# A change to a kernel

A Trainium2 kernel in raw Bass. Each change is traced through the code before it is run; then its result is given, and at the end why.

## The inputs

From the reference program:

~~~python
D_MODEL = 1024
BATCH = 1
SEQ = 512
DEPTH = 2
A_HEADS = 4
A_HEAD_DIM = 256
A_WIDTH = A_HEADS * A_HEAD_DIM
A_CHUNK = 64
CONV_WIDTH = 4
B_GROUPS = 4
B_GROUP_DIM = 256
B_WIDTH = B_GROUPS * B_GROUP_DIM
POOL_WINDOWS = (2, 4, 8, 16)
C_HEADS = 16
C_HEAD_DIM = 64
C_WIDTH = C_HEADS * C_HEAD_DIM
KV_RANK = 256
IDX_HEADS = 4
IDX_DIM = 64
TOP_K_MAX = 256
Q_BLOCK = 128
NUM_BUCKETS = 32
MAX_DISTANCE = 128
EPS = 1e-6
N_EVEN = (DEPTH + 1) // 2
N_ODD = DEPTH // 2
EVEN_SPLITS = (A_WIDTH, A_WIDTH, A_WIDTH, A_WIDTH, A_WIDTH, 2 * A_HEADS, B_WIDTH, B_WIDTH)
EVEN_IN = sum(EVEN_SPLITS)
ODD_SPLITS = (C_WIDTH, KV_RANK, IDX_HEADS * IDX_DIM, IDX_DIM, IDX_HEADS, C_WIDTH)
ODD_IN = sum(ODD_SPLITS)
N_MIXERS = 2
N_HEADS = 16
HEAD_DIM = 64
ATTN_WIDTH = N_HEADS * HEAD_DIM
A_KV_HEADS = 2
A_WINDOW = 128
B_KV_HEADS = 2
CMP_BLOCK = 32
CMP_STRIDE = 16
CMP_HIDDEN = 256
SEL_BLOCK = 64
SEL_TOPK = 16
SEL_LOCAL = 2
B_WINDOW = 512
REL_BUCKETS = 32
REL_MAX_DIST = 1024
def setup_inputs(seed=0):
    out = dict(first_inputs(seed))
    for name, value in second_inputs(seed + 1).items():
        if name != "x":
            out[name + "_2"] = value
    return out
def setup_inputs(seed=0):
    import zlib
    import numpy as np
    out = dict(_drawn_inputs(seed))
    spreads = {}
    factors = {'e_g_head': 5.278,
     'e_s_pool': 6.232,
     'o_norm': 4.941,
     'o_g_kv': 8.0,
     'o_g_q': 8.0,
     'o_g_k': 8.0,
     'attn_norm_2': 6.037,
     'a_b_qkv_2': 24.584,
     'a_sinks_2': 64.0,
     'a_b_o_2': 22.432,
     'b_cmp_pos_2': 200.0,
     'rel_table_2': 4.307,
     'ffn_norm_2': 8.0,
     'ffn_w_gu_2': 3.24,
     'ffn_w_down_2': 3.22,
     'b_w_in_2': 8.0,
     'b_cmp_w1_2': 8.0,
     'b_cmp_w2_2': 8.0,
     'b_w_o_2': 8.0}
    for name, (base, spread) in spreads.items():
        noise = np.random.default_rng([zlib.crc32(name.encode()), seed]).standard_normal(out[name].shape)
        drawn = base * np.exp(spread * noise) if base else spread * noise
        out[name] = jnp.asarray(drawn.astype(out[name].dtype))
    for name, factor in factors.items():
        out[name] = (out[name] * factor).astype(out[name].dtype)
    return out
~~~

## The kernel

This version passes the check below. Parts that the changes do not touch are left out, as marked.

~~~python
import math
from contextlib import ExitStack
import numpy as np
import concourse.bass as bass
from concourse import mybir
F32 = mybir.dt.float32
F32R = mybir.dt.float32r
ALU = mybir.AluOpType
ACT = mybir.ActivationFunctionType
AX_X = mybir.AxisListType.X
P = 128
SEQ = 512
DM = 1024
MT = DM // P
QT = SEQ // P
# ... lines 16 to 20 left out
HD = 64
NH = 16
TOPK = 128
DFF = 2816
NCMP = 31
# ... lines 26 to 31 left out
BIAS_L = 640
# ... lines 33 to 35 left out
SUM_BANK = 3
class Signal:
    def __init__(self, sem, base):
        self.sem = sem
        self.base = base
    def at(self, n):
        return n + self.base
    def advance(self, n):
        self.base += n
    def take(self, n):
        view = Signal(self.sem, self.base)
        self.base += n
        return view
class Stage:
    def on_sp(self, sp):
        pass
# ... lines 52 to 73 left out
    def __init__(self, slot, blocks, loads, need, units):
        self.slot, self.blocks, self.loads, self.need, self.units = slot, blocks, loads, need, units
class Dense(Stage):
    def __init__(self, k, name, x_hi, x_lo, steps, ready=None, readers=None, scale=None, beside=(), spread=None, evicted=None):
        self.k, self.name, self.x_hi, self.x_lo, self.steps = k, name, x_hi, x_lo, steps
        self.ready, self.scale, self.beside, self.spread, self.evicted = ready, scale, beside, spread, evicted
# ... lines 80 to 82 left out
        self.sizes, self.together, self.first, self.last = spec["sizes"], spec["together"], spec["first"], spec["last"]
# ... lines 84 to 90 left out
    def done(self, n=None, steps=None):
        k = self.k
        if n is None:
            n = self.tiles - 1
        before = k.tile_steps[self.tile0 + n][0]
        return CREDIT + before + (len(self.steps(n)) if steps is None else steps)
# ... lines 97 to 105 left out
        before, _, units = k.tile_steps[self.tile0 + n]
        summed, evac = k.sig("tile_summed"), k.sig("tile_steps")
        for i, (engine, step) in enumerate(self.steps(n)):
# ... lines 109 to 181 left out
    def __init__(self, k, added):
        self.k, self.added = k, added
        self.summed, self.var = k.sig("norm_summed").take(1), k.sig("norm_var").take(1)
        self.std, self.inv = k.sig("norm_std").take(1), k.sig("norm_inv").take(1)
# ... lines 186 to 201 left out
    def __init__(self, k, at):
        self.k, self.at = k, at
        self.made, self.added = k.sig("squares_made").take(MT), k.sig("squares_added").take(MT - 1)
# ... lines 205 to 207 left out
        k, evac = self.k, self.k.sig("tile_steps")
# ... lines 209 to 221 left out
    def __init__(self, k, n, src, hi, lo):
        self.k, self.n, self.src, self.hi, self.lo = k, n, src, hi, lo
        self.high, self.low = k.sig("x_high").take(n), k.sig("x_low").take(n)
# ... lines 225 to 235 left out
    def __init__(self, k, name, pairs, waits=()):
        self.k, self.pairs, self.waits = k, pairs, waits
        self.landed = k.sig(name).take(16 * len(pairs))
    def on_sp(self, sp):
        for dst, src in self.pairs:
            sp.dma_start(dst, src, allow_slow_non_contiguous=True).then_inc(self.landed.sem, 16)
    def wait(self, eng):
        eng.wait_ge(self.landed.sem, self.landed.at(16 * len(self.pairs)))
# ... lines 244 to 250 left out
    def __init__(self, k, xin, arrived):
        self.k, self.xin, self.arrived = k, xin, arrived
        self.turned, self.kept = k.sig("x_turned").take(MT), k.sig("x_kept").take(MT)
        self.high, self.low = k.sig("x_high").take(MT), k.sig("x_low").take(MT)
        self.made, self.added = k.sig("squares_made").take(MT), k.sig("squares_added").take(MT - 1)
# ... lines 256 to 303 left out
class BiasTables(Beside):
    def __init__(self, k, tab, hot, vec, inputs):
        self.k, self.tab, self.hot, self.vec, self.inputs = k, tab, hot, vec, inputs
        self.made, self.kept = k.sig("bias_made").take(3), k.sig("bias_kept").take(6)
# ... lines 308 to 318 left out
    def act(self, act, n):
# ... lines 320 to 326 left out
        if a == 2:
            act.wait_ge(self.kept.sem, self.kept.at(6))
            act.dma_start(k.d["s_bias"].rearrange("a h e -> h a e"), vec[:, :, :]).then_inc(k.sig("bias_spread").sem, 16)
class Pooling(Beside):
    def __init__(self, k, u, win, cnt, pooled, made, loads):
        self.k, self.u, self.win, self.cnt, self.pooled, self.made, self.loads = k, u, win, cnt, pooled, made, loads
    def pool(self, pool, n):
        if n == 0:
            pool.wait_ge(self.k.sig("tile_steps").sem, self.made)
            self.loads.wait(pool)
            self.k.pool(pool, self.u, self.win, self.cnt, self.pooled)
class Cut(Beside):
    def __init__(self, k, index, top):
        self.k, self.index, self.top = k, index, top
        self.found, self.marked = k.sig("idx_found").take(MT * 3), k.sig("idx_marked").take(MT * 3)
# ... lines 342 to 347 left out
            dve.wait_ge(found.sem, found.at(n * 3 + t))
            nc.vector.match_replace(index[t][:, :], top[:, t, :], index[t][:, :], CUT).then_inc(marked.sem, 1)
class Arrived(Stage):
    def __init__(self, loads):
        self.loads = loads
    def on_sp(self, sp):
        self.loads.wait(sp)
class After(Stage):
    def __init__(self, k, dense):
# ... lines 357 to 362 stand in the diff
        self.made = k.sig("window_bias").take(2)
    def on_dve(self, dve):
        self.loads.wait(dve)
        self.k.nc.vector.tensor_scalar(self.bqs, self.bq, -HD ** -0.5, None, ALU.mult).then_inc(self.made.sem, 1)
        self.k.nc.vector.tensor_scalar(self.sink, self.sink, -1.0, None, ALU.mult).then_inc(self.made.sem, 1)
    def on_act(self, act):
        act.wait_ge(self.made.sem, self.made.at(2))
class Latent(Stage):
    def __init__(self, k, ckv, gain, hi, lo):
        self.k, self.ckv, self.gain, self.hi, self.lo = k, ckv, gain, hi, lo
        self.squared, self.summed = k.sig("latent_squared").take(2), k.sig("latent_summed").take(1)
        self.root, self.scaled = k.sig("latent_root").take(3), k.sig("latent_scaled").take(2)
        self.high, self.low = k.sig("x_high").take(2), k.sig("x_low").take(2)
    def ready(self, pe, m):
        pe.wait_ge(self.low.sem, self.low.at(m + 1))
    def on_act(self, act):
# ... lines 379 to 383 left out
        for m in range(2):
            act.wait_ge(self.scaled.sem, self.scaled.at(m + 1))
            k.nc.scalar.activation(self.hi[:, m, :], self.ckv[:, m, :], ACT.Copy).then_inc(self.high.sem, 1)
    def on_pe(self, pe):
        k = self.k
        for m in range(2):
            pe.wait_ge(self.squared.sem, self.squared.at(m + 1))
            ins = k.nc.tensor.matmul(k.ps[SUM_BANK], k.ones[:, :], k.xtmp[:, m, :], start=(m == 0), stop=(m == 1))
# ... lines 392 to 407 left out
class Kernel:
# ... lines 409 to 412 left out
        self.banks = ctx.enter_context(nc.psum_tensor("banks", [P, 8, 512], F32))
        self.ps = [self.banks[:, i, :] for i in range(8)]
# ... lines 415 to 418 left out
        self.tile_steps = []
    def place(self, name, shape, dt, at):
        self.stage_n += 1
        return self.nc.alloc_sbuf_tensor_at(f"{name}_{self.stage_n}", shape, dt, offset=at)
    def sb(self, ctx, name, shape, dt=F32):
        at = self.room_used
# ... lines 425 to 430 left out
    def sig(self, name):
        if name not in self.signals:
            credit = CREDIT if name in CREDITED else 0
            self.signals[name] = Signal(self.ctx.enter_context(self.nc.semaphore(name)), credit)
        return self.signals[name]
    def block(self):
        return self.nc.Block(no_gpsimd_drain=True)
# ... lines 438 to 440 left out
            def _(sp):
                for stage in stages:
                    stage.on_sp(sp)
            @block.scalar
            def _(act):
                for stage in stages:
                    stage.on_act(act)
            @block.tensor
            def _(pe):
                for stage in stages:
                    stage.on_pe(pe)
            @block.vector
            def _(dve):
                for stage in stages:
                    stage.on_dve(dve)
            @block.gpsimd
            def _(pool):
                for stage in stages:
                    stage.on_pool(pool)
    def load(self, pairs):
        loads = Loads(self, "small_loads", pairs)
        with self.block() as block:
            @block.sync
            def _(sp):
                loads.on_sp(sp)
                loads.wait(sp)
    def turn(self, tiles, src, dst):
        nc, turned, kept = self.nc, self.sig("tile_turned"), self.sig("tile_kept")
        with self.block() as block:
            @block.tensor
            def _(pe):
                for m in range(tiles):
                    pe.wait_ge(kept.sem, kept.at(m - 1))
                    for t in range(4):
                        ins = nc.tensor.transpose(self.banks[:, m % 2, t * P:(t + 1) * P], src(m, t), self.ident[:, :])
                    ins.then_inc(turned.sem, 1)
            @block.vector
            def _(dve):
                for m in range(tiles):
                    dve.wait_ge(turned.sem, turned.at(m + 1))
                    nc.vector.tensor_copy(dst(m), self.ps[m % 2][:, :].rearrange("p (t c) -> p t c", t=4)).then_inc(kept.sem, 1)
        turned.advance(tiles)
        kept.advance(tiles)
    def norm_heads(self, x, heads, width, member, spread, gain, scaled_gain=None, scale=None):
# ... lines 485 to 494 left out
            def _(act):
                for m in range(MT):
                    act.wait_ge(summed.sem, summed.at(m - 1))
                    nc.scalar.activation(sq[:, m % 2, :], x[:, m, :], ACT.Square).then_inc(squared.sem, 1)
                act.wait_ge(root.sem, root.at(1))
                nc.scalar.activation(rs[:, 0, :], rs[:, 0, :], ACT.Sqrt).then_inc(root.sem, 1)
# ... lines 501 to 591 left out
        for to, src in chunk.loads:
# ... lines 593 to 610 left out
    def keep(self, dst, scale=None):
# ... lines 612 to 635 left out
        self.scale = lambda: RowScale(self, squares.all_added())
        self.stream_ready = lambda pe, m: pe.wait_ge(self.sig("tile_steps").sem, dense.done(m))
# ... lines 638 to 642 left out
        self.ident = tensor("ident", [P, P])
# ... lines 644 to 648 left out
        self.xs_at = self.room_used
# ... lines 650 to 660 left out
            def _(pool):
                for n in CREDITED:
                    pool.sem_inc(self.signals[n].sem, CREDIT)
                nc.gpsimd.memset(self.ones[:, :], 1.0).then_inc(started, 1)
                pool.wait_ge(started, 1)
# ... lines 666 to 729 left out
            def gate(n):
                return [("dve", lambda ps: nc.vector.tensor_tensor(tmp[:, n % 2, :], ps, rb, ALU.mult)),
                        ("act", lambda ps: nc.scalar.activation(tmp[:, n % 2, :], tmp[:, n % 2, :], ACT.Silu)),
                        ("dve", lambda ps: nc.vector.scalar_tensor_tensor(yb[:, n, :], yb[:, n, :], spool[:, n:n + 1],
                                                                          tmp[:, n % 2, :], ALU.mult, ALU.mult))]
            self.fuse(Dense(self, "e_zb", xh, xl, gate, spread=(0, (8, 8))))
            with ExitStack() as c2:
                vt = self.sb(c2, "vt", [P, QT, DM])
# ... lines 738 to 742 left out
                    gi = self.sb(c3, "gates", [4, 2, 512])
# ... lines 744 to 784 left out
            def _(dve):
                nc.vector.tensor_scalar(ap, ap, -1.0, None, ALU.mult).then_inc(negated.sem, 1)
    def clear(self, ap):
        nc, cleared = self.nc, self.sig("cleared")
        with self.block() as block:
            @block.vector
            def _(dve):
                nc.vector.memset(ap, 0.0).then_inc(cleared.sem, 1)
    def pool(self, pool, u, win, cnt, pooled):
        nc, step = self.nc, self.sig("pool_step")
# ... lines 795 to 813 left out
        nc, mixed, kept = self.nc, self.sig("pool_mixed"), self.sig("pool_kept")
# ... lines 815 to 826 left out
            def _(act):
                for m in range(MT):
                    act.wait_ge(mixed.sem, m + 1)
                    nc.scalar.activation(yb[:, m, :], self.ps[m % 2][:, :], ACT.Copy).then_inc(kept.sem, 1)
# ... lines 831 to 869 left out
            def _(pe):
                pe.wait_ge(row.sem, 8)
                for t in range(4):
                    ins = nc.tensor.transpose(self.ps[0][:, 4 * t:4 * t + 4], a[:, t * P:(t + 1) * P], self.ident[0:4, 0:4])
                ins.then_inc(colsum.sem, 1)
            @block.sync
            def _(sp):
                sp.wait_ge(row.sem, 12)
                sp.dma_start(scratch[0], M).then_inc(stored.sem, 16)
                sp.dma_start(scratch[1], em).then_inc(stored.sem, 16)
                sp.wait_ge(stored.sem, 32)
    def recall(self, c, qk, vt, acol, ha):
        nc, scratch = self.nc, self.d["s_rows"]
        spread, floors = self.sig("gate_rows_spread"), self.sig("gate_floors_spread")
        kh = self.sb(c, "kh", [P, 2, 512])
        vh = self.sb(c, "vh", [P, QT, 256])
        W = self.sb(c, "Wst", [P, QT, 512])
# ... lines 887 to 892 left out
        scores, gaps, decays = self.sig("mem_scores"), self.sig("mem_gaps"), self.sig("mem_decays")
        weighed, masked = self.sig("mem_weighed"), self.sig("mem_masked")
        read, tail = self.sig("mem_read"), self.sig("mem_tail")
        with self.block() as block:
# ... lines 897 to 942 left out
            def _(pool):
                with pool.Fori(0, 4) as h:
                    for s in range(QT):
                        pool.wait_ge(weighed.sem, h * 4 + (s + 1 + CREDIT))
                        nc.gpsimd.tensor_tensor(W[:, s, 0:P], W[:, s, 0:P], tri[:, :], ALU.mult).then_inc(masked.sem, 1)
            @block.tensor
            def _(pe):
                with pe.Fori(0, 4) as h:
                    pe.wait_ge(k_staged.sem, h + (1 + CREDIT))
                    for s in range(QT):
                        n, t = 512 - s * P, s * P
                        pe.wait_ge(weighed.sem, h * 4 + (s - 1 + CREDIT))
                        for k in range(2):
                            ins = nc.tensor.matmul(self.ps[s % 2][:, 0:n], kh[:, k, s * P:(s + 1) * P],
                                                   flat(qk[:, rows(h * 2 + k), t:512]), start=(k == 0), stop=(k == 1))
                        ins.then_inc(scores.sem, 1)
# ... lines 959 to 961 left out
                    for o, lhs in ((4, None), (2, 0), (3, 1)):
                        for s in range(QT):
                            n, t = 512 - s * P, s * P
                            st = self.ones[:, :] if lhs is None else vh[:, s, lhs * P:(lhs + 1) * P]
                            ins = nc.tensor.matmul(self.ps[o][:, t:512], st, W[:, s, 0:n], start=(s == 0),
                                                   stop=(s == QT - 1))
                        ins.then_inc(read.sem, 1)
    def spread_bias(self, act, a, heads):
        first, n = heads
        if (a, first) == (0, 0):
            act.wait_ge(self.sig("bias_spread").sem, 16)
# ... lines 973 to 979 stand in the diff
        TURN, MIX, FINISH = 3, 4, 5
        sg = self.sig
        landed = [sg("att_bias0"), sg("att_bias1")]
        scores, logits = sg("att_scores"), sg("att_logits")
        probs, dens = sg("att_probs"), sg("att_dens")
# ... lines 985 to 999 stand in the diff
            block = c.enter_context(self.block())
            def S(s, x):
                return self.banks[:, 2 * (s % 2) + x, :]
            def O(s):
                return self.banks[:, 7, 0:P]
# ... lines 1005 to 1015 stand in the diff
                                  ap=[[BIAS_L - 1, P], [P * BIAS_L, 2], [1, n_bias]])
                    sp.dma_start(bias[:, m % 2], src).then_inc(landed[m % 2].sem, 16)
            @block.tensor
            def _(pe):
                def score(s):
                    m, t, e = steps[s]
                    k0, nk, _ = keys(t)
                    pe.wait_ge(logits.sem, logits.at((s - 1) * 2))
                    masked = mask is not None and t > 0
# ... lines 1025 to 1027 left out
                    for x in range(2):
                        r = slice(64 * x, 64 * x + 64)
                        ins = nc.tensor.matmul(S(s, x)[:, 0:nk], q[r, m, t * P:(t + 1) * P], k(e, m, x)[r, k0:k0 + nk],
                                               start=not masked, stop=True)
                    ins.then_inc(scores.sem, 1)
                def turn(s):
                    blocks = keys(steps[s][1])[2]
                    pe.wait_ge(kept.sem, kept.at(s - 1))
                    pe.wait_ge(ready.sem, ready.at((s + 1) * 2))
                    for b, (_, r) in enumerate(blocks):
                        for x in range(2):
                            ins = nc.tensor.transpose(T[s % 2][0:r, (2 * b + x) * P:(2 * b + x + 1) * P],
                                                      probs_of[s % 4][:, x, pad + b * P:pad + b * P + r], self.ident[:, :])
                    ins.then_inc(turned.sem, 1)
                def mix(s):
                    m, t, e = steps[s]
                    blocks = keys(t)[2]
                    pe.wait_ge(outs.sem, outs.at(s))
                    pe.wait_ge(kept.sem, kept.at(s + 1))
                    last = len(blocks) - 1
                    for b, (kb, r) in enumerate(blocks):
                        for x in range(2):
                            ins = nc.tensor.matmul(O(s)[64 * x:64 * x + 64, :], v(e, m, x, kb, r),
                                                   turned_of[s % 2][0:r, (2 * b + x) * P:(2 * b + x + 1) * P],
                                                   start=(b == 0), stop=(b == last))
                    ins.then_inc(mixed.sem, 1)
                for s in range(NS + FINISH):
                    if s < NS:
                        score(s)
                    if 0 <= s - TURN < NS:
                        turn(s - TURN)
                    if 0 <= s - MIX < NS:
                        mix(s - MIX)
            @block.vector
            def _(dve):
                def logit(s):
                    m, t, e = steps[s]
# ... lines 1065 to 1071 stand in the diff
                        nc.vector.tensor_copy(pr[:, :, 0], sink[:, 2 * m:2 * m + 2])
                    dve.wait_ge(scores.sem, scores.at(s + 1))
                    for x in range(2):
                        first = -CUT if sink is None else sink[:, 2 * m + x:2 * m + x + 1]
                        nc.vector.tensor_tensor_reduce(out=pr[:, x, pad:pad + nk], in0=S(s, x)[:, 0:nk], in1=b[:, x, :],
                                                       scale=1.0, scalar=first, op0=ALU.add, op1=ALU.min,
                                                       accum_out=st[:, s % 4, 0, x:x + 1]).then_inc(logits.sem, 1)
                def share(s):
                    dve.wait_ge(probs.sem, probs.at((s + 1) * 2))
                    nc.vector.reciprocal(st[:, s % 4, 2, :], st[:, s % 4, 1, :]).then_inc(dens.sem, 1)
                def finish(s):
                    m, t, e = steps[s]
                    o = out[:, m, t * P:(t + 1) * P]
                    dve.wait_ge(mixed.sem, mixed.at(s + 1))
                    if add:
                        nc.vector.tensor_tensor(o, O(s), o, ALU.add).then_inc(outs.sem, 1)
                    elif times is not None:
                        nc.vector.tensor_tensor(o, O(s), times[:, m, t * P:(t + 1) * P], ALU.mult).then_inc(outs.sem, 1)
                    else:
                        nc.vector.tensor_copy(o, O(s)).then_inc(outs.sem, 1)
# ... lines 1092 to 1099 left out
            def _(pool):
                def divide(s):
                    m, t, e = steps[s]
                    nk = keys(t)[1]
                    pool.wait_ge(dens.sem, dens.at(s + 1))
                    for x in range(2):
                        pr = probs_of[s % 4][:, x, pad:pad + nk]
                        g = 1.0 if gate is None else gate(e, m, x, t)
                        nc.gpsimd.tensor_scalar(pr, pr, st[:, s % 4, 2, x:x + 1], g, ALU.mult, ALU.mult).then_inc(ready.sem, 1)
# ... lines 1109 to 1111 left out
            def _(act):
                def exp(s):
                    nk = keys(steps[s][1])[1]
                    act.wait_ge(logits.sem, logits.at((s + 1) * 2))
                    for x in range(2):
                        pr = probs_of[s % 4][:, x, 0:pad + nk]
                        nc.scalar.activation(pr, pr, ACT.Exp, bias=st[:, s % 4, 0, x:x + 1], scale=-1.0,
                                             accum_out=st[:, s % 4, 1, x:x + 1]).then_inc(probs.sem, 1)
                def keep(s):
                    blocks = keys(steps[s][1])[2]
                    r, w = blocks[0][1], 2 * P * len(blocks)
                    act.wait_ge(mixed.sem, mixed.at(s - 1))
                    act.wait_ge(turned.sem, turned.at(s + 1))
                    nc.scalar.activation(turned_of[s % 2][0:r, 0:w], T[s % 2][0:r, 0:w], ACT.Copy).then_inc(kept.sem, 1)
                for s in range(NS + FINISH):
                    if s < NS:
# ... lines 1128 to 1135 stand in the diff
    @staticmethod
    def causal(t):
        return 0, (t + 1) * P, [(b, P) for b in range(t + 1)]
    def odd(self):
        nc, d = self.nc, self.d
        hi, lo = self.xs_hi, self.xs_lo
        xh, xl = (lambda k: hi[:, k, :]), (lambda k: lo[:, k, :])
        rb = self.rb[:, :]
        with ExitStack() as c2:
            qT = self.sb(c2, "qT", [P, MT, 512])
            kT = self.sb(c2, "kT", [P, MT, 512])
            vt = self.sb(c2, "vt2", [P, QT, DM])
# ... lines 1148 to 1150 left out
            with ExitStack() as c3:
                ckv = self.sb(c3, "ckv", [P, 2, 512])
                small = self.sb(c3, "odd_small", [P, 5])
                member, spread = self.sb(c3, "member", [P, MT, NH]), self.sb(c3, "spread", [NH, MT, P])
# ... lines 1155 to 1244 left out
        nc, done = self.nc, self.sig("idx_masked")
# ... lines 1246 to 1256 left out
        split = Split(self, MT, lambda m: self.oT[:, m, :], lambda m: o_hi[:, m, :], lambda m: o_lo[:, m, :])
# ... lines 1258 to 1263 left out
        small = self.win_small
# ... lines 1265 to 1302 left out
    def feed_forward(self, layer, c):
# ... lines 1304 to 1306 left out
        T = DFF // P
        a_hi, a_lo = self.sb(c, f"a_hi{layer}", [P, T, 512], F32R), self.sb(c, f"a_lo{layer}", [P, T, 512], F32R)
        tmp = self.ff_tmp
        def steps(n):
# ... lines 1311 to 1319 left out
        gu = Dense(self, f"ff_gu{layer}", lambda k: hi[:, k, :], lambda k: lo[:, k, :], steps, ready=self.stream_ready,
                   scale=self.scale())
        ready = lambda pe, k: pe.wait_ge(self.sig("tile_steps").sem, gu.done(2 * k + 1))
        return gu, self.residual(f"ff_down{layer}", lambda k: a_hi[:, k, :], lambda k: a_lo[:, k, :], 3 if layer == 0 else 6, ready)
    def sparse(self):
        nc, d = self.nc, self.d
        hi, lo = self.xs_hi, self.xs_lo
        xh, xl = (lambda k: hi[:, k, :]), (lambda k: lo[:, k, :])
        rb = self.rb[:, :]
        with ExitStack() as c:
            split, oh, ol = self.split_out(c)
            a_out = self.residual("a_out", oh, ol, 4, split.ready, bias=self.win_small[:, 11:19])
        with ExitStack() as c:
            gu, down = self.feed_forward(0, c)
        with ExitStack() as c2:
            qT = self.sb(c2, "qT_s", [P, MT, 512])
# ... lines 1336 to 1343 stand in the diff
                w2 = self.sb(c3, "cmp_w2", [P, 2, 2, P])
                pos = self.sb(c3, "cmp_pos", [P, 2, 16])
                cT = self.sb(c3, "cmpT", [P, 2, 2, 512])
                vF = self.sb(c3, "vF_s", [P, 3, 512])
                w2d = d["b_cmp_w2_2"][0].rearrange("s (m p) c -> s p m c", p=P)
                loads = Loads(self, "compress_loads", [(seen[:, :], d["c_seen"])] + [pair for s in range(2) for pair in (
                    (pos[:, s], d["b_cmp_pos_2"][0, s].rearrange("(j e) c -> (e c) j", e=2)),
                    (w1[:, s], d["b_cmp_w1_2"][0, s].rearrange("(j p) c -> p j c", p=P)),
                    (w2[:, s, :, 0:HD], w2d[s]), (w2[:, s, :, HD:P], w2d[s]))])
                both = [cT[:, 0], cT[:, 1], kT[:, 0], kT[:, 1]]
                tmp = self.ff_tmp
                def rest_steps(n):
                    t = tmp[:, n % 2, :]
                    if n >= 4:
                        out = [("dve", lambda ps: nc.vector.tensor_tensor(vF[:, n - 4, :], ps, rb, ALU.mult))]
                        if n == 6:
                            out.append(("act", lambda ps: nc.scalar.activation(vF[:, 2, :], vF[:, 2, :], ACT.Sigmoid)))
                        return out
                    def part(g, to):
                        return ("act", lambda ps: nc.scalar.activation(both[n][64 * to:64 * to + 64, g, :],
                                                                       t[64 * g:64 * g + 64, :], ACT.Copy))
                    return [("dve", lambda ps: nc.vector.tensor_tensor(t, ps, rb, ALU.mult))] + [
                        part(g, to) for g in range(2) for to in range(2)]
# ... lines 1367 to 1426 stand in the diff
                nc.vector.tensor_scalar(a0, a0, 0.044715, 1.0, ALU.mult, ALU.add).then_inc(step.sem, 1)
                dve.wait_ge(step.sem, 3)
# ... lines 1429 to 1459 stand in the diff
        final = self.scale()
        gained = self.sig("final_scaled").take(MT)
        with ExitStack() as c:
            y = self.sb(c, "y", [P, MT, 512])
            tok = self.sb(c, "tok", [P, QT, DM])
            with self.block() as block:
                @block.tensor
                def _(pe):
                    final.pe(pe)
                @block.scalar
                def _(act):
                    final.act(act)
                @block.vector
                def _(dve):
                    final.dve(dve)
                    for m in range(MT):
                        nc.vector.scalar_tensor_tensor(y[:, m, :], self.hT[:, m, :], self.gains[:, 6, m:m + 1], self.rb[:, :],
                                                       ALU.mult, ALU.mult).then_inc(gained.sem, 1)
# ... lines 1478 to 1480 left out
                def _(sp):
                    sp.dma_start(out[0].rearrange("(t p) c -> p t c", p=P), tok[:, :, :]).then_inc(stored.sem, 16)
                    sp.wait_ge(stored.sem, 16)
def build(nc, dram, out):
# ... lines 1485 to 1489 left out
            k.oT = k.sb(c, "oT", [P, MT, 512])
# ... lines 1491 to 1509 left out
    pos = np.arange(SEQ)
# ... lines 1511 to 1526 left out
def kernel(**inputs):
# ... lines 1528 to 1532 left out
    dram = {n: nc.dram_tensor(f"in_{n}", a.shape, F32, kind="ExternalInput").ap() for n, a in arrays.items()}
    dram["s_rows"] = nc.dram_tensor("s_rows", (2, 4, 512), F32, kind="Internal").ap()
    dram["s_bias"] = nc.dram_tensor("s_bias", (3, NH, BIAS_L), F32, kind="Internal").ap()
    dram["s_skew"] = nc.dram_tensor("s_skew", (3, NH, P, BIAS_L), F32, kind="Internal").ap()
# ... lines 1537 to 1540 left out
~~~

## The check

Each version is built for the chip and then run in the instruction-level simulator with its race detector on. The run must end, and the outputs must be finite and agree with the reference within bounds. A version can fail by a data race, a semaphore race, a deadlock, NaN or inf, wrong values, a read of memory that it has not written, or a refusal by the build. The simulator fills memory that was never written with NaN and refuses most reads of bytes that still belong to an earlier tile. The race detector takes semaphore waits and drains, with what follows from them, as order. Queue order serves between TensorE's matmuls and transposes, except in the row-tile case below; on another engine it does not order a compute instruction's write after an earlier compute instruction's read, whatever the distance. It also counts as data races, when nothing orders them, two engines on one PSUM bank and 32-partition quadrant, reads included; two matmuls from different row tiles of one tiling mode into one bank and quadrant; and two Pool instructions in which different Q7 cores both read or both write the same 16 partitions, the cores being counted from each operand's start partition. A wait on an engine's compute instruction covers its earlier compute instructions. Most reads of SBUF or PSUM bytes last written under another tensor's name are refused, padding included.

## Change 1, to the kernel above

~~~diff
--- before.py
+++ after.py
@@ -357,6 +357,20 @@
         self.k, self.dense = k, dense
     def on_sp(self, sp):
         sp.wait_ge(self.k.sig("tile_steps").sem, self.dense.done())
+class HeadBias(Stage):
+    def __init__(self, k, table, bias, last):
+        self.k, self.table, self.bias, self.last = k, table, bias, last
+        self.landed = k.sig("head_bias").take(16 * 4)
+    def on_sp(self, sp):
+        k = self.k
+        sp.wait_ge(k.sig("bias_spread").sem, 16 * (1 + 2 * 3))
+        sp.wait_ge(k.sig("tile_steps").sem, self.last.done())
+        for g in range(4):
+            src = bass.AP(tensor=k.d["s_skew"].tensor, offset=(self.table * NH + 4 * g) * P * BIAS_L + 127,
+                          ap=[[BIAS_L - 1, P], [P * BIAS_L, 4], [1, 512]])
+            sp.dma_start(self.bias[:, 4 * g:4 * g + 4, :], src).then_inc(self.landed.sem, 16)
+    def wait(self, eng):
+        eng.wait_ge(self.landed.sem, self.landed.at(16 * 4))
 class WindowBias(Stage):
     def __init__(self, k, loads, bq, bqs, sink):
         self.k, self.loads, self.bq, self.bqs, self.sink = k, loads, bq, bqs, sink
@@ -973,7 +987,7 @@
         src = bass.AP(tensor=self.d["s_bias"].tensor, offset=(a * NH + first) * BIAS_L, ap=[[BIAS_L, n], [0, P], [1, BIAS_L]])
         act.dma_start(self.d["s_skew"][a, first:first + n], src).then_inc(self.sig("bias_spread").sem, 16)
     def attention(self, q, k, v, keys, n_bias, table, out, add=False, times=None, mask=None, sink=None, gate=None,
-                  bias_at=None, branches=1):
+                  branches=1, bias_all=None):
         nc = self.nc
         steps = [(m, t, e) for m in range(MT) for e in range(branches) for t in (3, 1, 2, 0)]
         NS = len(steps)
@@ -985,15 +999,19 @@
         ready, turned, kept, mixed = sg("att_ready"), sg("att_turned"), sg("att_kept"), sg("att_mixed")
         outs = sg("att_outs")
         pad = 0 if sink is None else 1
-        bias = self.place("bias", [P, 2, 2, n_bias], F32, self.xs_at)
         with ExitStack() as c:
             n = self.stage_n
             self.stage_n += 1
             big, small = 1024 + 2 * pad, 512 + 2 * pad
-            prob = self.place("prob", [P, 2, big + small], F32, self.xs_at + 8192)
+            if bias_all is None:
+                bias = self.place("bias", [P, 2, 2, n_bias], F32, self.xs_at)
+                prob = self.place("prob", [P, 2, big + small], F32, self.xs_at + 8192)
+                pT = self.place("pT", [P, 1024 + 512], F32, self.xs_at + 22528)
+            else:
+                prob = self.sb(c, "prob", [P, 2, big + small])
+                pT = self.sb(c, "pT", [P, 1024 + 512])
             probs_of = [prob[:, 0, 0:big], prob[:, 0, big:], prob[:, 1, 0:big], prob[:, 1, big:]]
             probs_of = [ap.rearrange("p (x n) -> p x n", x=2) for ap in probs_of]
-            pT = self.place("pT", [P, 1024 + 512], F32, self.xs_at + 22528)
             turned_of = [pT[:, 0:1024], pT[:, 1024:1536]]
             st = self.sb(c, f"stat{n}", [P, 4, 3, 2])
             T = [self.banks[:, 4:6, :].rearrange("p a b -> p (a b)"), self.banks[:, 6, :]]
@@ -1005,11 +1023,14 @@
             def bias_of(s):
                 m, t, e = steps[s]
                 nk = keys(t)[1]
-                return bias[:, m % 2, :, n_bias - nk:n_bias] if bias_at is None else bias[:, m % 2, :, bias_at(t, nk)]
+                if bias_all is not None:
+                    return bias_all[:, 2 * m:2 * m + 2, n_bias - nk:n_bias]
+                return bias[:, m % 2, :, n_bias - nk:n_bias]
             @block.sync
             def _(sp):
-                sp.wait_ge(sg("bias_spread").sem, 16 * (1 + 2 * 3))
-                for m in range(MT):
+                if bias_all is None:
+                    sp.wait_ge(sg("bias_spread").sem, 16 * (1 + 2 * 3))
+                for m in range(MT if bias_all is None else 0):
                     if m >= 2:
                         sp.wait_ge(logits.sem, logits.at(8 * branches * (m - 1)))
                     src = bass.AP(tensor=self.d["s_skew"].tensor, offset=(table * NH + 2 * m) * P * BIAS_L + 127 + 512 - n_bias,
@@ -1065,7 +1086,7 @@
                     nk = keys(t)[1]
                     pr = probs_of[s % 4]
                     b = bias_of(s)
-                    if (t, e) == (steps[0][1], 0):
+                    if bias_all is None and (t, e) == (steps[0][1], 0):
                         dve.wait_ge(landed[m % 2].sem, landed[m % 2].at((m // 2 + 1) * 16))
                     dve.wait_ge(turned.sem, turned.at(s - 3))
                     if sink is not None:
@@ -1128,8 +1149,9 @@
                         exp(s)
                     if 0 <= s - TURN < NS:
                         keep(s - TURN)
-        for sgn in landed:
-            sgn.advance(16 * (MT // 2))
+        if bias_all is None:
+            for sgn in landed:
+                sgn.advance(16 * (MT // 2))
         for sgn, k_ in ((logits, 2), (probs, 2), (ready, 2), (dens, 1), (scores, 1), (turned, 1), (kept, 1), (mixed, 1),
                         (outs, 1)):
             sgn.advance(NS * k_)
@@ -1336,8 +1358,8 @@
             kT = self.sb(c2, "kT_s", [P, 2, 2, 512])
             vt = self.sb(c2, "vt_s", [P, 2, QT, P])
             gt = self.sb(c2, "gt_s", [P, QT, P])
-            kcT = self.sb(c2, "kcT", [P, 2, 32])
-            vc = self.sb(c2, "vc", [32, 2, HD])
+            kb = self.sb(c2, "key_blocks", [P, 2, 64])
+            vb = self.sb(c2, "value_blocks", [P, 2, P])
             seen = self.sb(c2, "seen", [P, 1])
             with ExitStack() as c3:
                 w1 = self.sb(c3, "cmp_w1", [P, 2, 16, 256])
@@ -1367,60 +1389,62 @@
                 b_q = Dense(self, "b_q", xh, xl, self.keep(lambda n: qT[:, n, :], -HD ** -0.5), ready=self.stream_ready,
                             scale=self.scale())
                 b_rest = Dense(self, "b_rest", xh, xl, rest_steps)
-                self.fuse(split, a_out, gu, down, b_q, After(self, down), loads, b_rest, Arrived(loads))
-                outs = [vt[:, 0], vt[:, 1], gt[:, :, :]]
-                self.turn(3, lambda m, t: vF[:, m, t * P:(t + 1) * P], lambda m: outs[m])
-                self.compress(c3, cT, w1, w2, pos, kcT, vc)
-            self.scale_rows(gt[:, 0, :], seen)
+                bias_all = self.place("bias_all", [P, NH, 512], F32, self.xs_at)
+                whole = HeadBias(self, 2, bias_all, b_rest)
+                self.fuse(split, a_out, gu, down, b_q, After(self, down), loads, b_rest, Arrived(loads), whole)
+                self.compress(c3, cT, w1, w2, pos, kb, vb, vF, [vt[:, 0], vt[:, 1], gt[:, :, :]], seen)
             gate = lambda g: lambda e, m, x, t: gt[:, t, 80 + 3 * (2 * m + x) + g:81 + 3 * (2 * m + x) + g]
-            def cmp_keys(t):
-                n = 8 * t + 7
-                return 0, n, [(0, n)]
-            self.attention(qT, lambda e, m, x: kcT[:, m // 4, :], lambda e, m, x, b, r: vc[0:r, m // 4, :], cmp_keys, 512, 2, self.oT,
-                           gate=gate(0),
-                           bias_at=lambda t, nk: slice(415 - P * t, 416 - P * t + 16 * (nk - 1), 16))
+            self.compressed(qT, kb, vb, gt, bias_all, whole)
             gates = lambda e, m, x, t: gate(1 + e)(e, m, x, t)
             self.attention(qT, lambda e, m, x: kT[:, e, m // 4, :],
                            lambda e, m, x, b, r: vt[0:r, e, b, (m // 4) * HD:(m // 4 + 1) * HD], self.causal, 512, 2, self.oT,
-                           add=True, gate=gates, branches=2)
+                           add=True, gate=gates, branches=2, bias_all=bias_all)
         with ExitStack() as c:
             split, oh, ol = self.split_out(c)
             b_out = self.residual("b_out", oh, ol, 5, split.ready)
         with ExitStack() as c:
             gu, down = self.feed_forward(1, c)
             self.fuse(split, b_out, gu, down)
-    def scale_rows(self, gt, seen):
-        nc, done = self.nc, self.sig("rows_scaled")
+    def compress(self, c, cT, w1, w2, pos, kb, vb, vF, turned_to, seen):
+        nc = self.nc
+        N = 64
+        blk = self.sb(c, "cmp_blk", [P, 2, 16, N])
+        hid = self.sb(c, "cmp_hid", [P, 256])
+        arg = self.sb(c, "cmp_arg", [P, 256])
+        hidT = self.sb(c, "cmp_hidT", [P, 2, 64])
+        wide = self.sb(c, "cmp_wide", [P, 2, 2, 4, 32])
+        cleared, built = self.sig("cmp_cleared"), [self.sig("cmp_built0"), self.sig("cmp_built1")]
+        made, step = self.sig("cmp_made"), self.sig("cmp_step")
+        second, turned, put = self.sig("cmp_second"), self.sig("cmp_turned"), self.sig("cmp_put")
+        rows_turned = self.sig("cmp_rows_turned")
+        h0, a0 = hid[:, :], arg[:, :]
+        H, K2, V2 = self.ps[3][:, 0:256], self.ps[5][:, 0:64], self.ps[6][:, 0:128]
+        HT = self.ps[4][:, 0:256].rearrange("p (m n) -> p m n", m=2)
+        def build(eng, s):
+            for half in range(2):
+                r = slice(64 * half, 64 * half + 64)
+                for h in range(2):
+                    x = cT[r, s, h, :].rearrange("p (b j e) -> p e j b", j=8, e=2)
+                    for b in range(2):
+                        ins = eng.tensor_tensor(
+                            blk[r, s, 8 * b:8 * b + 8, 32 * h:32 * h + NCMP], x[:, half, :, b:b + NCMP],
+                            pos[r, s, 8 * b:8 * b + 8].rearrange("p (j a) -> p j a", a=1).broadcast_to([64, 8, NCMP]),
+                            ALU.add)
+            ins.then_inc(built[s].sem, 1)
         with self.block() as block:
+            @block.gpsimd
+            def _(pool):
+                nc.gpsimd.memset(blk[:, :, :, NCMP:32], 0.0).then_inc(cleared.sem, 1)
+                nc.gpsimd.memset(blk[:, :, :, 32 + NCMP:64], 0.0).then_inc(cleared.sem, 1)
+                nc.gpsimd.memset(kb[:, :, :], 0.0).then_inc(cleared.sem, 1)
+                nc.gpsimd.memset(vb[:, :, :], 0.0).then_inc(cleared.sem, 1)
+                pool.wait_ge(cleared.sem, 4)
+                build(nc.gpsimd, 1)
             @block.vector
             def _(dve):
-                g = gt[:, 80:128].rearrange("p (h g) -> p h g", g=3)[:, :, 0]
-                nc.vector.tensor_scalar(g, g, seen[:, 0:1], None, ALU.mult).then_inc(done.sem, 1)
-    def compress(self, c, cT, w1, w2, pos, kcT, vc):
-        nc = self.nc
-        N = 2 * NCMP
-        blk = self.sb(c, "cmp_blk", [P, 2, 16, N])
-        hid = self.sb(c, "cmp_hid", [P, 2, 2 * N])
-        arg = self.sb(c, "cmp_arg", [P, 2, 2 * N])
-        built, made, step = self.sig("cmp_built"), self.sig("cmp_made"), self.sig("cmp_step")
-        second = self.sig("cmp_second")
-        h0, a0 = hid[:, :, :], arg[:, :, :]
-        with self.block() as block:
-            @block.vector
-            def _(dve):
-                for s in range(2):
-                    for half in range(2):
-                        r = slice(64 * half, 64 * half + 64)
-                        for h in range(2):
-                            x = cT[r, s, h, :].rearrange("p (b j e) -> p e j b", j=8, e=2)
-                            for b in range(2):
-                                ins = nc.vector.tensor_tensor(
-                                    blk[r, s, 8 * b:8 * b + 8, NCMP * h:NCMP * (h + 1)], x[:, half, :, b:b + NCMP],
-                                    pos[r, s, 8 * b:8 * b + 8].rearrange("p (j a) -> p j a", a=1).broadcast_to([64, 8, NCMP]),
-                                    ALU.add)
-                    ins.then_inc(built.sem, 1)
-                dve.wait_ge(made.sem, 2)
-                nc.vector.tensor_copy(h0, self.banks[:, 0:2, 0:2 * N]).then_inc(step.sem, 1)
+                build(nc.vector, 0)
+                dve.wait_ge(made.sem, 1)
+                nc.vector.tensor_copy(h0, H).then_inc(step.sem, 1)
                 dve.wait_ge(step.sem, 1)
                 nc.vector.tensor_tensor(a0, h0, h0, ALU.mult).then_inc(step.sem, 1)
                 dve.wait_ge(step.sem, 2)
@@ -1429,31 +1453,177 @@
                 nc.vector.tensor_tensor(a0, a0, h0, ALU.mult).then_inc(step.sem, 1)
                 dve.wait_ge(step.sem, 5)
                 nc.vector.tensor_tensor(h0, a0, h0, ALU.mult).then_inc(step.sem, 1)
-                dve.wait_ge(second.sem, 1)
-                nc.vector.tensor_copy(kcT[:, :, 0:NCMP], self.ps[2][:, 0:N].rearrange("p (h n) -> p h n", h=2))
-                nc.vector.tensor_copy(vc[0:NCMP, :, :], self.ps[3][0:NCMP, 0:2 * HD].rearrange("p (h n) -> p h n", h=2))
+                dve.wait_ge(turned.sem, 1)
+                for m in range(2):
+                    src = HT[:, m, 64:128].rearrange("p (h a n) -> p h a n", h=2, a=1).broadcast_to([P, 2, 4, 32])
+                    ins = nc.vector.tensor_copy(wide[:, m], src)
+                ins.then_inc(put.sem, 1)
+                dve.wait_ge(second.sem, 2)
+                dve.wait_ge(cleared.sem, 4)
+                for j in range(4):
+                    x = j % 2
+                    nc.vector.tensor_copy(vb[32 * j:32 * j + 32, :, 64 * x:64 * x + 64],
+                                          V2[32 * j:32 * j + 32, :].rearrange("p (g d) -> p g d", g=2))
+                dve.wait_ge(put.sem, 5)
+                g = turned_to[2][:, 0, 80:128].rearrange("p (h g) -> p h g", g=3)[:, :, 0]
+                nc.vector.tensor_scalar(g, g, seen[:, 0:1], None, ALU.mult)
             @block.scalar
             def _(act):
+                for i in range(3):
+                    act.wait_ge(rows_turned.sem, i + 1)
+                    nc.scalar.activation(turned_to[i], self.ps[i].rearrange("p (t c) -> p t c", t=4), ACT.Copy).then_inc(put.sem, 1)
                 act.wait_ge(step.sem, 4)
                 nc.scalar.activation(a0, a0, ACT.Sigmoid, scale=2 * math.sqrt(2 / math.pi)).then_inc(step.sem, 1)
+                act.wait_ge(turned.sem, 1)
+                act.wait_ge(put.sem, 3)
+                nc.scalar.activation(hidT[:, :, :], HT[:, :, 0:64], ACT.Copy).then_inc(put.sem, 1)
+                act.wait_ge(second.sem, 1)
+                act.wait_ge(cleared.sem, 4)
+                for x in range(2):
+                    nc.scalar.activation(kb[64 * x:64 * x + 64, :, 32 * x:32 * x + 32],
+                                         K2[64 * x:64 * x + 64, :].rearrange("p (g n) -> p g n", g=2), ACT.Copy)
             @block.tensor
             def _(pe):
+                for i in range(3):
+                    for t in range(4):
+                        ins = nc.tensor.transpose(self.ps[i][:, t * P:(t + 1) * P], vF[:, i, t * P:(t + 1) * P], self.ident[:, :])
+                    ins.then_inc(rows_turned.sem, 1)
+                pe.wait_ge(cleared.sem, 4)
                 for s in range(2):
-                    pe.wait_ge(built.sem, s + 1)
-                    for m in range(2):
-                        for j in range(16):
-                            ins = nc.tensor.matmul(self.ps[s][:, m * N:(m + 1) * N], w1[:, s, j, m * P:(m + 1) * P],
-                                                   blk[:, s, j, :], start=(j == 0), stop=(j == 15))
-                    ins.then_inc(made.sem, 1)
+                    pe.wait_ge(built[s].sem, 1)
+                for j in range(16):
+                    for s in range(2):
+                        ins = nc.tensor.matmul(H[64 * s:64 * s + 64, :], blk[:, s, j, :], w1[:, s, j, :], start=(j == 0), stop=(j == 15))
+                ins.then_inc(made.sem, 1)
                 pe.wait_ge(step.sem, 6)
                 for m in range(2):
-                    nc.tensor.matmul(self.ps[2][:, 0:N], w2[:, 0, m, :], hid[:, 0, m * N:(m + 1) * N], start=(m == 0), stop=(m == 1))
+                    ins = nc.tensor.transpose(HT[:, m, :], hid[:, m * P:(m + 1) * P], self.ident[:, :])
+                ins.then_inc(turned.sem, 1)
+                pe.wait_ge(put.sem, 5)
+                for m in range(2):
+                    ins = nc.tensor.matmul(K2, w2[:, 0, m, :], hidT[:, m, :], start=(m == 0), stop=(m == 1))
+                ins.then_inc(second.sem, 1)
                 for h in range(2):
                     for m in range(2):
-                        ins = nc.tensor.matmul(self.ps[3][0:NCMP, HD * h:HD * (h + 1)],
-                                               hid[:, 1, m * N + NCMP * h:m * N + NCMP * (h + 1)], w2[:, 1, m, 0:HD],
-                                               start=(m == 0), stop=(m == 1))
+                        ins = nc.tensor.matmul(V2[:, HD * h:HD * (h + 1)], wide[:, m, h].rearrange("p a n -> p (a n)"),
+                                               w2[:, 1, m, 0:HD], start=(m == 0), stop=(m == 1))
                 ins.then_inc(second.sem, 1)
+    def compressed(self, q, kb, vb, gt, bias, whole):
+        nc = self.nc
+        scores, logit = self.sig("few_scores"), self.sig("few_logit")
+        probs, share, kept, turned = self.sig("few_probs"), self.sig("few_share"), self.sig("few_kept"), self.sig("few_turned")
+        mixed, outs, cleared = self.sig("few_mixed"), self.sig("few_outs"), self.sig("few_cleared")
+        order = (0, 1, 2, 3)
+        with ExitStack() as c:
+            prob = self.sb(c, "few_prob", [P, QT, 512])
+            pT = self.sb(c, "few_pT", [P, 2, 512])
+            st = self.sb(c, "few_stat", [P, QT, 3, NH])
+            block = c.enter_context(self.block())
+            def count(t):
+                return 8 * t + 7
+            def heads(ap, t):
+                return ap.rearrange("p (h n) -> p h n", n=32)[:, :, 0:count(t)]
+            def spread(ap, t):
+                return ap.rearrange("p (h a) -> p h a", a=1).broadcast_to([P, NH, count(t)])
+            @block.gpsimd
+            def _(pool):
+                for t in order:
+                    nc.gpsimd.memset(prob[:, t, :], 0.0).then_inc(cleared.sem, 1)
+            @block.tensor
+            def _(pe):
+                def score(t):
+                    for m in range(MT):
+                        ins = nc.tensor.matmul(self.ps[t][:, 64 * m:64 * m + 64], q[:, m, t * P:(t + 1) * P], kb[:, m // 4, :],
+                                               start=True, stop=True)
+                    ins.then_inc(scores.sem, 1)
+                def turn(t):
+                    pe.wait_ge(share.sem, 4 * t + 4)
+                    if t >= 2:
+                        pe.wait_ge(kept.sem, t - 1)
+                    for b in range(4):
+                        ins = nc.tensor.transpose(self.ps[4 + t % 2][:, b * P:(b + 1) * P], prob[:, t, b * P:(b + 1) * P],
+                                                  self.ident[:, :])
+                    ins.then_inc(turned.sem, 1)
+                def mix(t):
+                    pe.wait_ge(kept.sem, t + 1)
+                    if t >= 1:
+                        pe.wait_ge(outs.sem, 2 * t)
+                    for m in range(MT):
+                        x, b = m % 2, m // 2
+                        r = slice(64 * x, 64 * x + 64)
+                        ins = nc.tensor.matmul(self.ps[6 + x][:, b * P:(b + 1) * P], vb[r, m // 4, :],
+                                               pT[r, t % 2, b * P:(b + 1) * P], start=True, stop=True)
+                    ins.then_inc(mixed.sem, 1)
+                score(0)
+                score(1)
+                score(2)
+                turn(0)
+                score(3)
+                mix(0)
+                for t in (1, 2, 3):
+                    turn(t)
+                    mix(t)
+            @block.vector
+            def _(dve):
+                def logits(t):
+                    n = count(t)
+                    at = 415 - P * t
+                    dve.wait_ge(scores.sem, t + 1)
+                    dve.wait_ge(cleared.sem, t + 1)
+                    nc.vector.tensor_tensor(heads(prob[:, t, :], t), heads(self.ps[t], t),
+                                            bias[:, :, at:at + 1 + 16 * (n - 1):16], ALU.add).then_inc(logit.sem, 1)
+                    dve.wait_ge(logit.sem, 3 * t + 1)
+                    nc.vector.tensor_reduce(st[:, t, 0, :], heads(prob[:, t, :], t), AX_X, ALU.min).then_inc(logit.sem, 1)
+                    dve.wait_ge(logit.sem, 3 * t + 2)
+                    nc.vector.tensor_tensor(heads(prob[:, t, :], t), heads(prob[:, t, :], t), spread(st[:, t, 0, :], t),
+                                            ALU.subtract).then_inc(logit.sem, 1)
+                def shares(t):
+                    dve.wait_ge(probs.sem, t + 1)
+                    nc.vector.tensor_reduce(st[:, t, 1, :], heads(prob[:, t, :], t), AX_X, ALU.add).then_inc(share.sem, 1)
+                    dve.wait_ge(share.sem, 4 * t + 1)
+                    nc.vector.reciprocal(st[:, t, 2, :], st[:, t, 1, :]).then_inc(share.sem, 1)
+                    dve.wait_ge(share.sem, 4 * t + 2)
+                    gate = gt[:, t, 80:128].rearrange("p (h g) -> p h g", g=3)[:, :, 0]
+                    nc.vector.tensor_tensor(st[:, t, 2, :], st[:, t, 2, :], gate, ALU.mult).then_inc(share.sem, 1)
+                    dve.wait_ge(share.sem, 4 * t + 3)
+                    nc.vector.tensor_tensor(heads(prob[:, t, :], t), heads(prob[:, t, :], t), spread(st[:, t, 2, :], t),
+                                            ALU.mult).then_inc(share.sem, 1)
+                whole.wait(dve)
+                logits(0)
+                logits(1)
+                shares(0)
+                logits(2)
+                shares(1)
+                logits(3)
+                shares(2)
+                shares(3)
+            @block.scalar
+            def _(act):
+                def exp(t):
+                    act.wait_ge(logit.sem, 3 * t + 3)
+                    nc.scalar.activation(heads(prob[:, t, :], t), heads(prob[:, t, :], t), ACT.Exp, scale=-1.0).then_inc(probs.sem, 1)
+                def keep(t):
+                    act.wait_ge(turned.sem, t + 1)
+                    if t >= 2:
+                        act.wait_ge(mixed.sem, t - 1)
+                    nc.scalar.activation(pT[:, t % 2, :], self.ps[4 + t % 2], ACT.Copy).then_inc(kept.sem, 1)
+                def out(t):
+                    act.wait_ge(mixed.sem, t + 1)
+                    for x in range(2):
+                        nc.scalar.activation(self.oT[:, x::2, t * P:(t + 1) * P], self.ps[6 + x].rearrange("p (b c) -> p b c", b=4),
+                                             ACT.Copy).then_inc(outs.sem, 1)
+                exp(0)
+                exp(1)
+                keep(0)
+                exp(2)
+                out(0)
+                keep(1)
+                exp(3)
+                out(1)
+                keep(2)
+                out(2)
+                keep(3)
+                out(3)
     def finish(self, out):
         nc = self.nc
         stored = self.sig("stored")
~~~

### Trace

1. Hunks in order.
   - `HeadBias`: four SP DMAs from `s_skew` into a 16-head table, semaphore `head_bias`, 64 in all.
   - `attention`: `bias_at` goes and `bias_all` comes; with it, `prob` and `pT` move from the xs region to `self.sb`, and the per-m bias DMAs and `landed` waits are skipped.
   - `sparse`: `kcT`/`vc` become `kb` [P,2,64] and `vb` [P,2,128]; `bias_all` is placed at `xs_at`; `turn` and `scale_rows` are folded into `compress`.
   - `compress`: rewritten over banks 0-6, with `cmp_cleared`, `cmp_built0/1`, `cmp_made`, `cmp_step`, `cmp_turned`, `cmp_put`, `cmp_second`, `cmp_rows_turned`.
   - `compressed`: new, banks 0-7, `few_*` semaphores, buffers `few_prob`, `few_pT`, `few_stat`.

2. `HeadBias` source. The offset is row start + 127 with partition step 639, so partition p reads columns 127-p to 638-p of its 640-wide row. Every address is inside. The destination slice [P,4,512] matches the source. `bias_spread` is awaited at 112, the value the removed wait used. Four DMAs share one semaphore, but the only wait is for the full 64, so partial counts do not mislead it.

3. Does `bias_all` overwrite live operands? It takes 16·512·4 = 32768 bytes at `xs_at`. Old `pT` ended at 22528 + 6144 = 28672. `hi` and `lo` are each read as eight 512-column tiles, 32768 bytes in all if nothing else sits there; the allocation lines are left out. The DMA waits for `self.last.done()`, where `last` is `b_rest`, the last reader of `xh`/`xl` in the fuse. The first reader of the table is DVE after `whole.wait(dve)`. The later `attention` reads it on the same engine, in a later block.

4. `attention` slices. `bias_all[:, 2m:2m+2, 512-nk:512]` gives the same heads and columns as the old `bias[:, m % 2]`. The `landed` wait and its `advance` are skipped together, so bases stay consistent.

5. Space. `compress` at its widest: c2 is 16384+8192+4096+2048+512+1024 plus `seen`, about 32.3 KB; c3 adds 49280, and the five local tensors add 12800, about 94.4 KB against about 90.7 KB before. The feed-forward buffers already take 90112. The base `room_used` is left out, so the total cannot be formed; growth is under 4 KB.

6. `compress`, building `blk`. Pool zeroes columns 31 and 63, then `kb` and `vb`, and waits `cleared` 4 before building s=1. DVE builds s=0 at columns 32h to 32h+30. Bytes are disjoint from the memset columns. Could Q7 cores collide? Pool's half 0 touches partitions 0-63 and half 1 touches 64-127, for inputs and outputs alike, and the 128-partition memsets are ordered by the wait. PE waits `cleared` 4 and both `built` semaphores, so all 64 columns are written before the matmul.

7. First matmuls. `H[64s:64s+64,:]` interleaves two accumulation groups in bank 3. s=0 writes quadrants 0-1 and s=1 writes quadrants 2-3. The Trainium skill's PSUM page says that groups in different quadrants of one bank are independent, so each `start` clears only its own bits. K is 128 for both, so there is no row-tile conflict.

8. GELU chain. `step` goes 1 (copy), 2 (square), 3 (scale and add), 4 (multiply), 5 (ACT sigmoid), 6 (final product). Each consumer waits for its producer. PE transposes after `step` 6 into `HT`, which is `self.ps[4][:, 0:256]`, then increments `turned` to 1.

9. Who reads bank 4 next? DVE: `dve.wait_ge(turned.sem, 1)`, then for m = 0 and 1 `tensor_copy(wide[:, m], src)` from `HT[:, m, 64:128]`, with `put` raised after the second. ACT: `act.wait_ge(turned.sem, 1)`, `act.wait_ge(put.sem, 3)`, then `activation(hidT[:, :, :], HT[:, :, 0:64], ACT.Copy)`. Both cover all 128 partitions of bank 4. Their columns differ, but the check counts two engines on one bank and quadrant as a race, reads included.

10. Does `put` 3 order ACT behind DVE? Its increments are three from ACT's row copies, one from DVE's `wide`, and one from ACT's `hidT`. ACT's three precede its sigmoid in the stream. DVE's increment needs `turned`, which needs `step` 6, hence `step` 5, the sigmoid; a wait on that instruction covers the three before it. So `put` is already 3 when `turned` arrives, and the wait adds nothing about DVE. Counting DVE's increment would need 4.

11. Could another wait close it in the other direction? DVE's `wide` copies wait only for `turned`; they do not wait for ACT's `hidT`. PE's `put` 5 comes after both and orders only PE. The two reads are released by the same increment and are unordered. The PSUM page says that ScalarE-read with VectorE-read on one bank and quadrant raises `PSUM_COLLISION` even at disjoint columns.

12. Remaining `compress` places. `K2` is in bank 5, read by ACT after `second` 1; `V2` is in bank 6, read by DVE after `second` 2. Banks differ, and the zeroing is covered by `cleared` 4. The gate scaling on DVE waits `put` 5, after `gt` was written.

13. `compressed`. Scores for t use bank t. Transposes use bank 4+t%2, and from t=2 PE waits `kept` t-1: t=2 needs 1, t=3 needs 2. Mixes put row tile x into bank 6+x, so row tiles never share a bank, and `outs` 2t guards reuse. For t=3 the bias slice is 31 to 511 step 16, 31 entries; for t=0 it starts at 415 and has 7. Heads 2m and 2m+1 land in rows 64(m%2) onward of block m//2, matching `vb`'s block layout. Pool memsets are awaited through `cleared`. No further fault shows.

14. Weighing. The bank 4 conflict between DVE's `wide` copies and ACT's `hidT` copy exists on every schedule, since nothing orders the pair. It comes before `compressed` runs at all. Space stays unproven but shows no sign of overflow. The forecast is a data race, a PSUM bank conflict on bank 4 in `compress`.

Verdict before the run: it fails with a data race (chance of passing: 5 in 100).

### Result

The version failed with a data race.

~~~text
PsumBankConflict: PSUM bank conflict (core 0): Activation READ(banks) and the earlier DVE READ(banks) both use PSUM bank 4, partitions 0-31, and nothing orders them: the earlier instruction is DVE instruction #1263 and engine Activation is only synchronized with DVE instructions through #1261.
Prior Instruction I-12983 : DVE TensorCopy out=[dt.float32@cmp_wide_105_12944_set+256:[[512, 128], [1, 256]]] in=[dt.float32@banks_set+2240:[[4096, 128], [32, 2], [0, 4], [1, 32]]]  update:S[cmp_put]++1
Current Instruction I-13004 : ACT Activation wait:S[cmp_put]>=3 out=[dt.float32@cmp_hidT_104_12943_set:[[128, 128], [1, 128]]] in=[dt.float32@banks_set+2048:[[4096, 128], [128, 2], [1, 64]], 0, 1, 0] func=ActivationFunctionType.Copy  update:S[cmp_put]++1
~~~

## Trying a fix

Steps 9 to 11 found this. DVE #1263 is the second `wide` copy, and the Activation instruction is the `hidT` copy, both on bank 4. Its `cmp_put` wait for 3 is met by ACT's own row copies; only 4 also counts DVE's increment.

~~~diff
--- before.py
+++ after.py
@@ -1476,5 +1476,5 @@
                 nc.scalar.activation(a0, a0, ACT.Sigmoid, scale=2 * math.sqrt(2 / math.pi)).then_inc(step.sem, 1)
                 act.wait_ge(turned.sem, 1)
-                act.wait_ge(put.sem, 3)
+                act.wait_ge(put.sem, 4)
                 nc.scalar.activation(hidT[:, :, :], HT[:, :, 0:64], ACT.Copy).then_inc(put.sem, 1)
                 act.wait_ge(second.sem, 1)
~~~

Before `hidT`, exactly four increments of `cmp_put` exist, three from ACT and one from DVE, so 4 puts both `wide` reads first. DVE needs only `turned` there, so no cycle arises, and the waits for 5 still count all five. No space is added. The remaining risk is a fault that this stop hid: `compressed` and the `attention` call with `bias_all` have not run yet, and their values are untested. A recount of their waits shows none. Chance of passing: 88 in 100.

The patched version passed the check.

The run confirms that this order was the only thing missing for the check; the patched version was not run on a chip. The patch cures the fault: 4 cannot be reached without DVE's increment, so both `wide` copies have read bank 4 first. It gives up the overlap of ACT's `hidT` copy with them. With ACT's wait left at 3, making DVE wait for `put` 4 before its `wide` copies would order the pair the other way; with both waits at 4, neither engine could go on.

## Why change 1 failed

The rule is in the check and in the Trainium skill's PSUM page: two engines on one bank and quadrant must be ordered, reads and disjoint columns included. Before the change, DVE alone read PSUM in `compress`, and ACT ran only the sigmoid on `a0`.

A chip is exposed too: the PSUM page measured `PSUM_COLLISION` and mostly wrong data for overlapping ScalarE and VectorE reads, if the two meet in time.

The trace in hindsight. Steps 9 to 11 decided it, and they hold.

The space sums recount: 94,340 bytes against 90,692, a growth of 3,648. The total rested on the left-out `room_used`, and step 3's end of the xs region on left-out allocation lines. The patched version leaves `HeadBias`, the placement of `bias_all`, every allocation and the whole of `compressed` unchanged, so its pass settles those doubts for the check.

To carry over. When ScalarE and VectorE both read the same PSUM bank and 32-partition quadrant, look for a wait that orders the two reads even if their columns differ. Count whether a shared semaphore's threshold can be met by the waiting engine's own increments.
